# A change to a kernel

A Trainium2 kernel in raw Bass. Each change is traced through the code before it is run; then its result is given, and at the end why.

## The inputs

From the reference program:

~~~python
D_MODEL = 1024
BATCH = 1
SEQ = 1024
DEPTH = 1
N_META = 16
GLA_WIDTH = D_MODEL // 2
GLA_HEADS = 4
GLA_DV = GLA_WIDTH // GLA_HEADS
GLA_DK = GLA_DV // 2
GLA_QK = GLA_HEADS * GLA_DK
GATE_RANK = 16
GATE_NORM = 16.0
CHUNK = 64
SUB = 16
CONV_CH = D_MODEL - GLA_WIDTH
CONV_K = 3
D_FF = 4 * D_MODEL
EPS = 1e-6
PROJ_SIZES = (GLA_QK, GLA_QK, GLA_WIDTH, GLA_WIDTH, GATE_RANK, CONV_CH, CONV_CH, CONV_CH)
PROJ_WIDTH = 2 * GLA_QK + 2 * GLA_WIDTH + GATE_RANK + 3 * CONV_CH
_first_inputs = first_inputs
_narrow_inputs = first_inputs
HEAD_DIM = 64
W_FOX = (D_MODEL * 3 // 8) // HEAD_DIM * HEAD_DIM
N_HEADS_FOX = W_FOX // HEAD_DIM
CONV_CH_2 = D_MODEL // 4
W_DIL = D_MODEL - W_FOX - CONV_CH_2
N_HEADS_DIL = W_DIL // HEAD_DIM
DILATION_PAIRS = ((128, 1), (512, 4), (2048, 16))
CONV_K_2 = 31
FFN_CONV_K = 3
D_FF_2 = ((8 * D_MODEL // 3 + 127) // 128) * 128
Q_BLOCK = 128
OFF_QA = 0
OFF_KA = OFF_QA + W_FOX
OFF_VA = OFF_KA + W_FOX
OFF_FA = OFF_VA + W_FOX
def setup_inputs(seed=0):
    out = dict(first_inputs(seed))
    for name, value in second_inputs(seed + 1).items():
        if name != "x":
            out[name + "_2"] = value
    for name, value in third_inputs(seed + 2).items():
        if name != "x":
            out[name + "_3"] = value
    return out
def setup_inputs(seed=0):
    import zlib
    import numpy as np
    out = dict(_drawn_inputs(seed))
    spreads = {}
    factors = {'norm1_pre_3': 3.638, 'norm1_post_3': 3.91, 'b_pool_3': 3.636}
    for name, (base, spread) in spreads.items():
        noise = np.random.default_rng([zlib.crc32(name.encode()), seed]).standard_normal(out[name].shape)
        drawn = base * np.exp(spread * noise) if base else spread * noise
        out[name] = jnp.asarray(drawn.astype(out[name].dtype))
    for name, factor in factors.items():
        out[name] = (out[name] * factor).astype(out[name].dtype)
    return out
~~~

## The kernel

This version passes the check below. Parts that the changes do not touch are left out, as marked.

~~~python
from contextlib import ExitStack
import numpy as np
import concourse.bass as bass
from concourse import mybir
F = mybir.dt.float32
R = mybir.dt.float32r
BF = mybir.dt.bfloat16
U8 = mybir.dt.uint8
ALU = mybir.AluOpType
ACT = mybir.ActivationFunctionType
AX = mybir.AxisListType
MUL, ADD, SUB, MAX, MIN = ALU.mult, ALU.add, ALU.subtract, ALU.max, ALU.min
P = 128
S = 1024
# ... lines 15 to 21 left out
DN = {"up": "dn", "fa1_": "fa2_", "fup": "fdn"}
UP = {dn: t for t, dn in DN.items()}
NQ = {"up": 16, "fa1_": 16, "fup": 22}
ORD = {"up": 2, "fa1_": 3, "fup": 2}
SZ = {"up": [8, 4, 4, 8, 8], "fa1_": [8, 4, 4, 8, 8], "fup": [8, 8, 6]}
FST = {t: [sum(z[:g]) for g in range(len(z))] for t, z in SZ.items()}
# ... lines 28 to 37 stand in the diff
NEG = -1e30
W2 = 6
COLS = {}
def _columns():
    at = 0
# ... lines 43 to 53 left out
        self.sem, self.step, self.n, self.at = sem, step, 0, {}
    def inc(self, *names):
        self.n += self.step
        for name in names:
            assert self.at.get(name, self.n) == self.n, name
            self.at[name] = self.n
        return self.sem, self.step
# ... lines 61 to 67 left out
    def wait_ge(self, sem, value):
        if value > self.passed.get(sem.name, 0):
            self.passed[sem.name] = value
            self.e.wait_ge(sem, value)
# ... lines 72 to 80 left out
def v3(ap, n):
    return ap.rearrange("p (a b) -> p a b", a=n)
def half(hf):
    return slice(512 * hf, 512 * hf + 512)
def blk(c):
    return slice(P * c, P * c + P)
def stream(d):
# ... lines 88 to 96 left out
        plan(f"cb{m}", d["w_in"][12 + m])
    def phases(up, dn, t):
# ... lines 99 to 104 stand in the diff
        plan(f"wo{m}", d["w_out"][m])
    phases("w_up", "w_down", "up")
# ... lines 107 to 140 left out
def sub(ap, li):
    w, lo = (2 * LEVELS[li], LEVELS[li]) if li < 7 else (2, li - 7)
# ... lines 143 to 173 left out
def build(nc, d, out):
    ctx = ExitStack()
    with ctx:
# ... lines 177 to 179 left out
        XO, HO = base, base + 32768
        GO = HO + 65536
        WO = GO + 65536
        RO = WO + 24576
        TO = RO + 4096
        CO = TO + 12288
        def at(name, off, shape, dt=F):
            return nc.alloc_sbuf_tensor_at(name, list(shape), dt, offset=off)
# ... lines 188 to 194 left out
        def unit(name, region, n, shape, dt=F):
            return at(name, region + 4096 * n, shape, dt)
        X = at("X", XO, [P, 8, S])
        HH, HL = at("HH", HO, [P, 8, S], R), at("HL", HO + 32768, [P, 8, S], R)
        GH, GL = at("GH", GO, [P, 8, S], R), at("GL", GO + 32768, [P, 8, S], R)
# ... lines 200 to 203 left out
        T = [at(f"T{i}", TO + 4096 * i, [P, S]) for i in range(3)]
        ps = [ctx.enter_context(nc.psum_tensor(f"ps{i}", [P, 1024], F)) for i in range(3)]
        misc = ctx.enter_context(nc.psum_tensor("ps3", [P, 1024], F))
# ... lines 207 to 240 left out
        Q, K, B = (unit(n, GO, i, [P, 2, S]) for n, i in (("Q", 0), ("K", 2), ("B", 4)))
        V, D, AT = unit("V", GO, 6, [P, 8, 512]), unit("D", GO, 10, [P, 2, S]), unit("AT", GO, 12, [P, 4, S])
        XL = [unit("XL0", XO, 0, [P, 2, S]), unit("XL1", XO, 2, [P, 2, S])]
# ... lines 244 to 309 left out
        widx = {name: i for i, (name, ap, sp_) in enumerate(wl)}
# ... lines 311 to 317 left out
        HXF, HF, GF = unit("HXF", HO, 0, [P, 8, S]), unit("HF", HO, 8, [P, 8, S]), unit("GF", GO, 8, [P, 8, S])
        OAT = {"p4": GO, "p7": GO + 16384, "p5": GO + 32768, "p6": GO + 49152}
        OH = {p: at(f"OH{p}", OAT[p], [P, 4, 512], R) for p in OAT}
        OL = {p: at(f"OL{p}", OAT[p] + 8192, [P, 4, 512], R) for p in OAT}
        OF = {p: at(f"OF{p}", OAT[p] + 8192, [P, 4, 512]) for p in OAT}
        AR = [T[1], RT, T[2]]
# ... lines 324 to 330 stand in the diff
            if name == "fa2_4_7":
                return HL[:, 0, :]
            if name in SPLIT:
# ... lines 334 to 343 left out
        def part(t, n, p):
            a, b = pair_of(t, n)
            if p in ("p5", "p6", "p3"):
                i = ("p5", "p6", "p3").index(p) + 3 * (n % 2)
                return (HXF[:, i, half(1)], HH[:, i, half(1)]) if i < 4 else (HF[:, i - 4, half(1)], HL[:, i - 4, half(1)])
            name, h = {"p1": (a, 0), "p2": (a, 1), "p7": (b, 0), "p4": (b, 1)}[p]
            return raw_of(name)[:, half(h)], wlo_of(name)[:, half(h)]
# ... lines 351 to 356 stand in the diff
            k, h = {"p1": (k, 0), "p2": (k + 4, 0), "p3": (k + 4, 1)}[p]
            return HH[:, k, half(h)], HL[:, k, half(h)]
        WAS = {t: [x for x in (tile_name(t, f) for f in range(2 * ORD[t])) if x in ridx][-2:] for t in DN}
        def corners(t, n):
            xz, yw = ps[slot[t + " xz"]], ps[slot[t + " yw"]]
            return xz[:, half(0)], xz[:, half(1)], yw[:, half(0)], yw[:, half(1)]
# ... lines 363 to 375 stand in the diff
            return dma["h0" if ORD[t] == 2 else "h2"](f"{t}h 28" if ORD[t] == 2 else f"{t}h 30")
        def spilled(t, f):
            return dma[f"h{f % 4}"](f"{t}h {f}")
# ... lines 379 to 383 left out
        def following(t, n):
            return widx["{}{}_{}".format(DN[t], *divmod(n + 1, 8))]
# ... lines 386 to 388 left out
        slot = {}
# ... lines 390 to 420 left out
        def freed(g):
            for c in (dv, ac):
                if "free " + g in c.at:
                    return c("free " + g)
            return dv("free " + g)
# ... lines 426 to 448 left out
        def tensor(e):
# ... lines 450 to 452 left out
            held = [None] * 3
            turn = [0]
# ... lines 455 to 470 left out
            def weights(name, nk, m=P):
                lo = [wlo_of(name)[:, m * k:m * k + m] for k in range(nk)]
# ... lines 473 to 475 left out
            def begin(name, hi, lo, toks, nk, k0=0, m=P, ks=None, between=None):
                whi_, wlo_ = weights(name, nk, m)
                o_ = take(name)
# ... lines 479 to 511 left out
            def halves(names, hi, lo, toks, nk, k0=0, between=None, along=False):
                parts = []
                for hf in range(2):
                    order = [(n, k) for k in range(4) for n in (0, 1)] + [(2, k) for k in range(4)] if along and hf == 0 else []
                    order += [(n, k) for k in range(len(order) // 3, nk) for n in range(len(names))] if along else [(n, k) for n in range(len(names)) for k in range(nk)]
                    for n, k in order:
# ... lines 518 to 520 left out
                        o_, whi_, wlo_ = parts[n]
# ... lines 522 to 530 left out
            def fast(t, n):
                bx, bz, by, bw = corners(t, n)
                bank = {"p1": bx, "p2": bx, "p5": bz, "p3": bz, "p6": by, "p7": by, "p4": bw}
                for j, p in enumerate(PARTS):
                    q.wait_ge(*po(f"{t}lo {n} {p}"))
# ... lines 536 to 541 left out
                    elif n > ORD[t]:
                        q.wait_ge(*ac(f"fupc11a {n - 1}") if (t, p) == ("fup", "p1") else dv({"p1": f"{t}c11 {n - 1}", "p5": f"{t}c12a {n - 1}", "p6": f"{t}u3 {n - 1}", "p4": f"{t}c21a {n - 1}"}[p]))
                    wh, wl_ = wh_of(t, 7 * (n - ORD[t]) + j), part(t, n, p)[1]
                    for k in range(4):
                        if n == ORD[t] and p in OAT:
                            q.wait_ge(*either(f"{t}o{p[1]}l {k}"))
                        hi, lo = operand(p, k)
                        e.matmul(bank[p], wh[:, blk(k)], hi, start=k == 0 and p not in ("p2", "p7", "p3"), stop=False, skip_group_check=True)
                        e.matmul(bank[p], wh[:, blk(k)], lo, start=False, stop=False, skip_group_check=True)
                        i = e.matmul(bank[p], wl_[:, blk(k)], hi, start=False, stop=k == 3, skip_group_check=True)
# ... lines 552 to 563 stand in the diff
            def sums_half(n, hf, at_, *tok):
                for t in tok:
# ... lines 566 to 616 left out
            def spread(g, r, tok):
                o_ = take(g)
# ... lines 619 to 628 left out
            def turn8(g, src, *tok):
                o_ = take(g)
# ... lines 631 to 641 left out
            def h1(k):
# ... lines 643 to 649 left out
            for m in range(2):
                o_ = take(f"z{m}")
# ... lines 652 to 662 left out
            def fills(name):
                for x in FILL.get(name, ()):
                    a = x[1] if len(x) > 1 else 0
                    if x[0] == "pair":
                        t_ = x[2]
                        g = f"at{a}{t_}"
                        o_ = take(g)
# ... lines 670 to 679 left out
                    elif x[0] == "meta":
                        o_ = take("kdm")
# ... lines 682 to 687 left out
                    elif x[0] == "kv":
                        o_ = take(f"kv{a}")
# ... lines 690 to 701 left out
                    elif x[0] == "front":
                        o_ = take(f"o{a}")
# ... lines 704 to 715 left out
                    elif x[0] == "back":
                        o_ = take(f"oT{a}")
# ... lines 718 to 1022 left out
            def pool_out(m):
                o_ = take(f"yb{m}")
# ... lines 1025 to 1035 left out
            def spatial(m):
                o_ = take(f"sp{m}")
# ... lines 1038 to 1077 left out
                    spread_half("nf", 0, misc, dv("nf r1 h0"))
            job("fa1_3", hhs, hls, lambda k: [], 8, between=lambda k: k == 2 and spread_half("nx", 1, misc, dv("nx r1 h1")))
# ... lines 1080 to 1086 stand in the diff
            for n_, (t_, tok) in enumerate(((T[2], dv("nf acc5 h1")), (T[1], ac("nf sq6 h1")), (T[0], ac("nf sq7 h1")))):
                q.wait_ge(*tok)
# ... lines 1089 to 1092 left out
        def scalar(e):
# ... lines 1094 to 1097 left out
            def highs(upto):
                while todo and widx[todo[0]] <= upto:
                    name = todo.pop(0)
                    q.wait_ge(*dma[f"w{widx[name] % 4}"](name))
                    t = UP.get(name.split("0_")[0])
                    if name == "fa1_0":
                        q.wait_ge(*dv("zu3"))
# ... lines 1105 to 1111 stand in the diff
                        q.wait_ge(*pe(f"{t}{NQ[t] - 1} p3"))
                    elif ridx[name] >= 2:
                        q.wait_ge(*pe(ring[ridx[name] - 2]))
                    e.activation(whi_of(name), v3(raw_of(name), 2) if name in SPLIT else raw_of(name), ACT.Copy).then_inc(*ac.inc("hi " + name))
# ... lines 1116 to 1164 left out
            def high(n, x, dst, *tok, scale=1.0):
                for t in tok:
                    q.wait_ge(*t)
                e.activation(dst, x, ACT.Copy, scale=scale).then_inc(*ac.inc(n))
# ... lines 1169 to 1177 left out
            def fast_hi(t, w):
                n, p = w // 7 + ORD[t], PARTS[w % 7]
                a, b = pair_of(t, n)
                if p in ("p1", "p2"):
                    q.wait_ge(*dma[f"w{widx[a] % 4}"](a))
                elif p == "p4":
                    q.wait_ge(*dma[f"w{widx[b] % 4}"](b))
                else:
                    q.wait_ge(*either(f"{t}s{p[1]} {n}"))
                if w > 3:
                    q.wait_ge(*pe(f"{t}{(w - 4) // 7 + ORD[t]} {PARTS[(w - 4) % 7]}"))
                else:
                    q.wait_ge(*pe(WAS[t][w // 2]))
                e.activation(wh_of(t, w), part(t, n, p)[0], ACT.Copy).then_inc(*ac.inc(f"{t}hi {n} {p}"))
            def fast_s(t, n):
                q.wait_ge(*pe(f"{t}{n} p1"))
                if t != "fup":
                    q.wait_ge(*spilled(t, earlier(t, n, 1)))
                elif n == ORD[t]:
                    q.wait_ge(*dv("cv1b"))
                elif n == ORD[t] + 1:
                    q.wait_ge(*spilled(t, 1))
                else:
                    q.wait_ge(*dv(f"fupcvb {n - 2}"))
                e.activation(hidden(t, n)[1][:, 1, :], corners(t, n)[0], ACT.Copy).then_inc(*ac.inc(f"{t}s {n}"))
# ... lines 1203 to 1208 left out
                    q.wait_ge(*ac.now())
                e.activation(x, x, ACT.Square).then_inc(*ac.inc(f"{t}sq {f}"))
# ... lines 1211 to 1216 stand in the diff
                m = ORD[t]
                for n in range(m, 16):
                    for j in range(7):
# ... lines 1220 to 1222 left out
                            fast_square(t, n - 1, 1, bias)
                        elif j == 1:
# ... lines 1225 to 1240 stand in the diff
                q.wait_ge(*dv(f"fupc21 {n}" if hf else f"fupc12 {n}"))
                q.wait_ge(*dv(f"fupc22 {n}" if hf else f"fupc11 {n}"))
# ... lines 1243 to 1246 left out
                e.activation(v3(o[:], 2), x, ACT.Identity, scale=col("ffn_w", 3 * f + 2), bias=col("ffn_b", f)).then_inc(*ac.inc(f"fupci{hf} {n}"))
            def conv_out(n):
                q.wait_ge(*dv(f"fupcvb {n}"))
                e.activation(TX, v3(ps[slot["fup cv"]][:], 2), ACT.Copy).then_inc(*ac.inc(f"fupbo {n}"))
# ... lines 1251 to 1336 left out
            def fills(name, only=None):
                for x in FILL.get(name, ()):
# ... lines 1339 to 1353 left out
                    elif x[0] == "front":
                        o_ = ps[slot[f"o{a}"]]
# ... lines 1356 to 1685 left out
            def mixed(m, hf=None):
                h = slice(0, S) if hf is None else half(hf)
                tag = "" if hf is None else f" h{hf}"
                o_ = ps[slot[f"wo3{m}"]][:, h]
# ... lines 1690 to 1745 left out
            def on_last7(m):
                square("nf", m, X[:, m, :], dv(f"fa2_ x4 {m}"), *([spilled("fa1_", f) for f in (28, 29, 30, 31)] if m == 0 else []))
                e.activation(X[:, m, :], X[:, m, :], ACT.Copy, scale=gains[:, 24 + m:25 + m]).then_inc(*ac.inc(f"xg {m}"))
# ... lines 1749 to 1777 left out
            for w in (2, 3):
                fast_hi("fa1_", w)
# ... lines 1780 to 1795 stand in the diff
                    q.wait_ge(*dv(f"fa2_ x4 {m} h{hf}"))
                    q.wait_ge(*dv(f"nf acc{m - 2}" if m < 7 else f"nf acc5 h{hf}"))
                    e.activation(T[(m - 1) % 2][:, h], X[:, m, h], ACT.Square).then_inc(*ac.inc(f"nf sq{m} h{hf}"))
                    e.activation(X[:, m, h], X[:, m, h], ACT.Copy, scale=gains[:, 24 + m:25 + m]).then_inc(*ac.inc(f"xg {m} h{hf}"))
                root_half("nf", hf, 512)
        def vector(e):
            q = Waits(e)
            def tt(o, a, b, op, *names):
                e.tensor_tensor(o, a, b, op).then_inc(*dv.inc(*names))
# ... lines 1805 to 1808 left out
            def by_rt(g, dst, *names):
                q.wait_ge(*pe(g))
                e.tensor_tensor(dst, ps[slot[g]][:], RT[:], MUL).then_inc(*dv.inc("free " + g, *names))
            def low(n, x, g, hi, dst):
                q.wait_ge(*ac(n.replace("hl", "hh")))
                e.scalar_tensor_tensor(out=dst, in0=x, scalar=g, in1=hi.bitcast(F), op0=MUL, op1=SUB).then_inc(*dv.inc(n))
# ... lines 1815 to 1899 left out
            def level(li):
                hsz = LEVELS[li]
                nb = S // (2 * hsz)
                bv, dv_, qv, kv, xv = (t[:].rearrange("p t (n w) -> p (t n) w", w=2 * hsz) for t in (B, D, Q, K, XL[li % 2]))
# ... lines 1904 to 2008 left out
            def to_x(name, m, *names):
                q.wait_ge(*pe(name))
                tt(X[:, m, :], ps[slot[name]][:], X[:, m, :], ADD, "free " + name, *names)
# ... lines 2012 to 2061 left out
            def fast_step(t, n, p, bias):
# ... lines 2063 to 2065 left out
                if p == "p6":
                    q.wait_ge(*ac(f"{t}s {n}"))
                    if n > ORD[t]:
                        q.wait_ge(*spilled(t, earlier(t, n, 0)))
# ... lines 2070 to 2084 left out
                    q.wait_ge(*dv.now())
                    finish(ha[:, 1, :], ha[:, 1, :], 1, bias, f"{t}c12 {n}")
# ... lines 2087 to 2106 stand in the diff
                to_x(f"wo{m}", m, f"x2 {m}")
                if m:
# ... lines 2109 to 2117 left out
            def row_step(n):
                for k in range(8):
                    for f in ADAS[n]:
                        w_, part_ = AR[f % 3][:, blk(k)], misc[:, 512 + P * (f % 4):640 + P * (f % 4)]
                        if k == 0:
                            q.wait_ge(*dma[f"ar{f % 3}"](f"ada{f}"))
                            q.wait_ge(*(dv(f"red ada{f - 4}") if f > 3 else ac("n2 rt")))
                            e.tensor_scalar(part_, w_, SC[:, 0:1], None, MUL).then_inc(*dv.inc(f"row{f} 0"))
# ... lines 2126 to 2471 left out
            def row2_step(n):
                for k in range(8):
                    for f in BROWS[n]:
                        w_, part_ = AR2[f % 4][:, blk(k)], misc[:, 512 + P * (f % 4):640 + P * (f % 4)]
# ... lines 2476 to 2551 left out
            for m in range(4):
# ... lines 2553 to 2565 left out
                for j in range(m + 1):
                    s_ = 1 << j
                    o_ = (a_, b_)[j % 2]
# ... lines 2569 to 2679 left out
            q.wait_ge(*pe("wo37"))
            operands1("fa1_")
# ... lines 2682 to 2689 stand in the diff
                    stt(OF["p6"][:, i, :], X[:, i + 4, half(1)], fc_gain(i + 4), OF["p5"][:, i, :], MUL, SUB, f"fa1_o6f {i}")
                    return
# ... lines 2692 to 2694 left out
            def fresh_low(p, i):
                q.wait_ge(*dv({"p5": f"fa1_o6f {i}", "p6": f"fa1_o7f {i}", "p4": f"fa1_o4f {i}", "p7": f"fa1_o7f {i}"}[p]))
# ... lines 2697 to 2702 left out
            q.wait_ge(*ac("nx rt"))
            for f in (1, 0, 2):
                drain("fa1_", f, True)
# ... lines 2706 to 2710 left out
            drain("fa1_", 3, True)
# ... lines 2712 to 2714 left out
            drain("fa1_", 4, True)
            for i in range(4):
# ... lines 2717 to 2728 stand in the diff
                name = f"fa2_4_{m}"
                q.wait_ge(*pe(name if hf else name + " h0"))
                q.wait_ge(*dv(f"fa2_ x3 {m}"))
# ... lines 2732 to 2762 left out
        def gpsimd(e):
# ... lines 2764 to 2767 left out
            def lows(upto):
                while todo and widx[todo[0]] <= upto:
                    name = todo.pop(0)
                    if name in LOW_V:
                        continue
                    q.wait_ge(*ac("hi " + name))
                    if name in SPLIT:
                        e.tensor_tensor(v3(wlo_of(name), 2), v3(raw_of(name), 2), whi_of(name).bitcast(F), SUB).then_inc(*po.inc("lo " + name))
                        continue
                    e.tensor_tensor(wlo_of(name), raw_of(name), whi_of(name).bitcast(F), SUB).then_inc(*po.inc("lo " + name))
            def behind(name):
                lows(widx[name] + 2)
            def tt(o, a, b, op, *names):
                e.tensor_tensor(o, a, b, op).then_inc(*po.inc(*names))
# ... lines 2782 to 2786 left out
            def low(n, x, hi, dst, tok):
                q.wait_ge(*tok)
                tt(dst, x, hi.bitcast(F), SUB, n)
# ... lines 2790 to 2821 left out
            def row_tile(name, vec, *tok):
                w_ = raw_of(name).rearrange("p (k m) -> p k m", k=8)
                q.wait_ge(*dma[f"w{widx[name] % 4}"](name))
# ... lines 2825 to 2827 left out
            def fast_lo(t, w):
                n, p = w // 7 + ORD[t], PARTS[w % 7]
                x, o = part(t, n, p)
                q.wait_ge(*ac(f"{t}hi {n} {p}"))
                if p in ("p1", "p4", "p5"):
                    q.wait_ge(*either(f"{t}s6 {n}"))
# ... lines 2834 to 2845 stand in the diff
                if n < LAST[t]:
                    lows(following(t, max(1, n)))
# ... lines 2848 to 2917 left out
            lows(widx[tile_name("fup", 2 * ORD["fup"] - 1)])
# ... lines 2919 to 2933 left out
            low("y3l1", UU[:, 1, :], HH[:, 1, :], HL[:, 1, :], ac("y3h1"))
            behind("zu3")
# ... lines 2936 to 2942 stand in the diff
                for k in (0, 1, 3, 4, 6):
# ... lines 2944 to 2946 left out
        def sync(e):
            q = Waits(e)
            w_todo = list(range(len(wl)))
            def load(sem_name, o, i, name):
                e.dma_start(o, i).then_inc(*dma[sem_name].inc(name))
            def loads(upto):
# ... lines 2953 to 2958 stand in the diff
                    dst = raw_of(name)
                    if len(ap.shape) == 3:
                        dst = dst.rearrange("p (k m) -> p k m", k=ap.shape[1])
                    load(f"w{j % 4}", dst, ap, name)
# ... lines 2963 to 2983 left out
            def gates(c):
                if c > 1:
                    q.wait_ge(*po(f"yl c{c - 2}"))
# ... lines 2987 to 2991 left out
            for m in range(4):
                for n in ("cc", "cx", "cb"):
# ... lines 2994 to 3000 left out
                    elif m == 3 and n == "cx":
                        q.wait_ge(*po("yl c7"))
# ... lines 3003 to 3011 left out
                if m < 3:
                    q.wait_ge(*dv(f"yc{m}"))
# ... lines 3014 to 3028 left out
            def reload(t, f, k, up, *tok):
                for x in tok:
# ... lines 3031 to 3036 stand in the diff
                    if t == "fup" and f == 3:
                        spill(t, 0, v3(T[CT[0][1]][:], 2), dv("fups0"))
                    behind(tile_name(t, f))
                    if f and t != "fup":
                        spill(t, f - 1, v3(T[(f - 1) % 3][:], 2), at_of(f"{t}s{f - 1}"))
                if t == "fup":
# ... lines 3043 to 3062 stand in the diff
                    spill(t, z, hidden(t, z)[0], dv(f"fups{z}"))
# ... lines 3064 to 3073 left out
            def row_load(f):
                q.wait_ge(*dv("red ada%d" % (f - 3) if f > 2 else "upc12 15"))
                if f in (0, 2):
                    q.wait_ge(*dma["h1" if f == 0 else "h2"]("uph 29" if f == 0 else "uph 30"))
                load(f"ar{f % 3}", AR[f % 3][:], d["w_ada"][f], f"ada{f}")
            fast_all("up")
            for n in range(40):
                if n > 32:
                    q.wait_ge(*dv(f"dn x4 {n - 33}"))
# ... lines 3083 to 3133 left out
            def row2_load(f):
# ... lines 3135 to 3139 left out
                else:
                    q.wait_ge(*(spilled("fup", late) if f % 4 in (1, 2) else dv(f"fupcvb {late}")))
# ... lines 3142 to 3162 left out
                behind(f"wo3{m}")
            for k in range(8):
# ... lines 3165 to 3174 stand in the diff
            for hf in range(2):
                for k in range(8):
# ... lines 3177 to 3179 left out
        (pe, ac, dv, po), dma = counts(Draft)
# ... lines 3181 to 3183 left out
        (pe, ac, dv, po), dma = counts(Count)
# ... lines 3185 to 3190 left out
        def _(e):
            sync(e)
        @block.scalar
        def _(e):
            scalar(e)
        @block.vector
        def _(e):
            vector(e)
        @block.gpsimd
        def _(e):
            gpsimd(e)
        @block.tensor
        def _(e):
# ... lines 3204 to 3309 left out
~~~

## The check

Each version is built for the chip and then run in the instruction-level simulator with its race detector on. The run must end, and the outputs must be finite and agree with the reference within bounds. A version can fail by a data race, a semaphore race, a deadlock, NaN or inf, wrong values, a read of memory that it has not written, or a refusal by the build. The simulator fills memory that was never written with NaN and refuses most reads of bytes that still belong to an earlier tile. The race detector takes semaphore waits and drains, with what follows from them, as order. Queue order serves between TensorE's matmuls and transposes, except in the row-tile case below; on another engine it does not order a compute instruction's write after an earlier compute instruction's read, whatever the distance. It also counts as data races, when nothing orders them, two engines on one PSUM bank and 32-partition quadrant, reads included; two matmuls from different row tiles of one tiling mode into one bank and quadrant; and two Pool instructions in which different Q7 cores both read or both write the same 16 partitions, the cores being counted from each operand's start partition. A wait on an engine's compute instruction covers its earlier compute instructions. Most reads of SBUF or PSUM bytes last written under another tensor's name are refused, padding included.

## Change 1, to the kernel above

~~~diff
--- before.py
+++ after.py
@@ -28,10 +28,24 @@
 LAST = {t: 8 * len(SZ[t]) - 1 for t in SZ}
 BROWS = [[4]] + [[3 * n + 2, 3 * n + 3, 3 * n + 4] for n in range(1, 14)] + [[]] * 10
 assert sum(BROWS, []) == list(range(4, 44))
+BLOCKS = (((1, 0), (1, 1), 1, (0, 0), None, 0, ((1, 0, 1), (1, 1, -1))),
+          ((1, 1), None, 0, (1, 0), (0, 0), -1, ((0, 0, 1), (1, 0, 1))),
+          ((0, 0), (0, 1), 1, (1, 1), None, 0, ((0, 0, -1), (0, 1, 1))),
+          ((0, 1), (1, 1), -1, (1, 0), (1, 1), 1, ((0, 0, 1),)),
+          ((0, 0), (1, 1), 1, (0, 0), (1, 1), 1, ((0, 0, 1), (1, 1, 1))),
+          ((1, 0), (0, 0), -1, (0, 0), (0, 1), 1, ((1, 1, 1),)),
+          ((0, 0), None, 0, (0, 1), (1, 1), -1, ((0, 1, 1), (1, 1, 1))))
+NK = 12
+NSTEP = len(BLOCKS) * NK
+BORDER = ([(k, j) for a in (0, 2) for k in (0, 1) for j in (a, a + 1)] + [(k, j) for k in range(2, NK - 2) for j in range(4)]
+          + [(k, j) for a in (0, 2) for k in (NK - 2, NK - 1) for j in (a, a + 1)])
+WPLACE = [v % 4 for v in range(NSTEP // 2 - 2)] + [1, 2]
+def writers(i, h):
+    return [b for b in range(len(BLOCKS)) if (i, h) in [o[:2] for o in BLOCKS[b][6]]]
 def tile_name(t, f):
     return f"fup{'ab'[f % 2]}{f // 2}" if t == "fup" else f"{t}{f}"
 FAST = {tile_name(t, f) for t in DN for f in range(2 * ORD[t], 2 * NQ[t])}
-SPLIT = ("dn0_0", "fa2_0_0", "fdn0_0")
+SPLIT = ("dn0_0", "fdn0_0")
 LOW_V = ("fa1_1", "fa1_2", "fa1_3")
 EARLY = ("qa1", "qa2", "ka0", "ka1")
 LEVELS = (64, 32, 16, 8, 4, 2, 1)
@@ -99,6 +113,8 @@
         for f in range(2 * NQ[t]):
             plan(tile_name(t, f), d[up][NQ[t] * (f % 2) + f // 2 if t == "fup" else f])
         for g, z in enumerate(SZ[t]):
+            if t == "fa1_" and g < 4:
+                continue
             for m in range(8):
                 plan(f"{DN[t]}{g}_{m}", d[dn][m, :, FST[t][g] * P:(FST[t][g] + z) * P])
     for m in range(8):
@@ -324,7 +340,15 @@
         TB = [HF[:, 2:4, half(1)], v3(T[1][:], 2), v3(T[2][:], 2), v3(T[0][:], 2)]
         TB2 = [v3(x[:], 2) for x in (RT, T[2], T[1], T[0])]
         AR2 = [T[2], RT, T[1], T[0]]
+        TB3 = [HF[:, 2:4, half(1)], v3(T[0][:], 2), v3(T[1][:], 2), v3(T[2][:], 2)]
         TX = TB[0]
+        GXF = unit("GXF", GO, 0, [P, 8, S])
+        BU = {(0, 0): [GF[:, k // 2, half(k % 2)] for k in range(NK)], (1, 0): [GXF[:, k // 2, half(k % 2)] for k in range(NK)],
+              (1, 1): [HXF[:, k, half(1)] for k in range(4, 8)] + [HF[:, k, half(1)] for k in (4, 5, 6, 7, 0, 1, 2, 3)],
+              (0, 1): [HXF[:, k, half(0)] for k in range(4, 8)] + [HF[:, k, half(0)] for k in range(4, 8)] + [HXF[:, k, half(1)] for k in range(4)]}
+        wplace = (WO, TO + 4096, WO + 8192, RO)
+        WF = [at(f"WF{i}", a, [P, 2048]) for i, a in enumerate(wplace)]
+        WR = [at(f"WR{i}", a, [P, 2048], R) for i, a in enumerate(wplace)]
         hsc = nc.dram_tensor("hsc", (32, P, S), F, kind="Internal").ap()
         def whi_of(name):
             n = int(np.prod(wl[widx[name]][1].shape[1:]))
@@ -351,6 +375,23 @@
         def wh_of(t, w):
             return at_whi[(ridx[WAS[t][0]] + w % 4 // 2) % 2][w % 2]
         at_whi = [[whi[i][:, half(h)] for h in range(2)] for i in range(2)]
+        def wblock(s, x, rounded=False):
+            v, k = divmod(s, 2)
+            return (WR if rounded else WF)[WPLACE[v]][:].rearrange("p (x j k m) -> p x j k m", x=2, j=4, k=2)[:, x, :, k, :]
+        def bring(s):
+            return HH[:, s % 4, half(0)], HL[:, s % 4, half(0)]
+        def bbank(b, j):
+            n = (4 * b + j) % 6
+            return ps[slot[f"S{n // 2}"]][:, half(n % 2)]
+        def btoken(b, j, i, h):
+            name = f"S+ {b} {j} {i}{h}"
+            return ac(name) if name in ac.at else dv(name)
+        def bload_of(l, h, k):
+            return dma[f"hr{k}"](f"S{l}{h} {k}")
+        def wload_of(s):
+            return dma[f"sg{WPLACE[s // 2]}"](f"SW {s // 2}")
+        def gf_sem(k):
+            return f"yc{k}" if k < 4 else f"yl{k - 4}"
         def operand(p, k):
             if p in OAT:
                 return OH[p][:, k, :], OL[p][:, k, :]
@@ -363,13 +404,13 @@
         def rowt(f):
             return (adat2 if f // 2 % 2 else adat)[:, f % 2, :]
         def hidden(t, n):
-            b, i = TB2 if t == "fup" else TB, (n - ORD[t]) % 2
+            b, i = {"fup": TB2, "fa1_": TB3, "up": TB}[t], (n - ORD[t]) % 2
             return b[2 * i], b[2 * i + 1]
         def earlier(t, n, hf):
             m = ORD[t]
             if n > m + 1:
                 return 2 * n - 4 + hf
-            return None if (n, hf) == (m, 0) else max(f for f in range(2 * m) if f % 3 == {(m, 1): 1, (m + 1, 0): 2, (m + 1, 1): 0}[n, hf])
+            return None if (n, hf) == (m, 0) else max(f for f in range(2 * m) if f % 3 == ({(m, 1): 1, (m + 1, 0): 2, (m + 1, 1): 0} if t == "up" else {(m, 1): 0, (m + 1, 0): 1, (m + 1, 1): 2})[n, hf])
         def last_tx(t):
             if t == "fup":
                 return dv("fups21")
@@ -552,12 +593,38 @@
                     freed_ = {"p2": pair_of(t, n)[:1], "p7": pair_of(t, n)[1:]}.get(p, ())
                     i.then_inc(*pe.inc(f"{t}{n} {p}", *freed_))
             def fast_all(t):
-                for g in (" yw", " xz") if t == "fup" else (" xz", " yw"):
+                for g in (" xz", " yw") if t == "up" else (" yw", " xz"):
                     take(t + g)
                 for n in range(ORD[t], NQ[t]):
                     fast(t, n)
                     if (t, n) == ("fup", ORD[t]):
                         take("fup cv")
+            def blocks(t):
+                slot["S1"], slot["S2"] = slot[t + " yw"], slot[t + " xz"]
+                slot["S0"] = 3 - slot["S1"] - slot["S2"]
+                q.wait_ge(*freed(held[slot["S0"]]))
+                for b, (wx, wy, ws, bu, bv, bs, outs) in enumerate(BLOCKS):
+                    for k, j in BORDER:
+                        s = NK * b + k
+                        o_, n = bbank(b, j), 4 * b + j
+                        if k == 0:
+                            if n > 5:
+                                for i, h, sg in BLOCKS[(n - 6) // 4][6]:
+                                    q.wait_ge(*btoken(*divmod(n - 6, 4), i, h))
+                            elif n > 1:
+                                q.wait_ge(*freed(t + (" yw" if n < 4 else " xz")))
+                        q.wait_ge(*dv(f"S lT {s}"))
+                        q.wait_ge(*po(f"S lW {s}"))
+                        (hi, lo), wh, wl_ = bring(s), wblock(s, 1, True)[:, j, :], wblock(s, 0, True)[:, j, :]
+                        e.matmul(o_, wh, hi, start=k == 0, stop=False, skip_group_check=True)
+                        e.matmul(o_, wh, lo, start=False, stop=False, skip_group_check=True)
+                        i_ = e.matmul(o_, wl_, hi, start=False, stop=k == NK - 1, skip_group_check=True)
+                        done_ = ([f"S {s}"] if j == 3 else []) + ([f"SM {b} {j // 2}"] if k == NK - 1 and j % 2 else [])
+                        if done_:
+                            i_.then_inc(*pe.inc(*done_))
+                for n in range(3):
+                    held[slot[f"S{n}"]] = f"S{n}"
+                turn[0] = slot["S2"]
             def down(t, n):
                 g, j = divmod(n, 8)
                 job(f"{DN[t]}{g}_{j}", hhs if g % 2 else ghs, hls if g % 2 else gls, lambda k: [either(f"{DN[t]}l {FST[t][g] + k}")], SZ[t][g])
@@ -1080,7 +1147,8 @@
             for f in range(4, 2 * ORD["fa1_"]):
                 job(f"fa1_{f}", hhs, hls, lambda k: [], 8)
             fast_all("fa1_")
-            for n in range(37):
+            blocks("fa1_")
+            for n in range(32, 37):
                 down("fa1_", n)
             halves(["fa2_4_5", "fa2_4_6", "fa2_4_7"], ghs, gls, lambda k, hf: [either(f"fa2_l {24 + k}")], 8, between=tail)
             q.wait_ge(*ac("nf sd h0"))
@@ -1105,7 +1173,9 @@
                     elif name in ("wo37", "fa1_3"):
                         q.wait_ge(*pe("sp3"))
                     elif name == "fa2_4_7":
-                        q.wait_ge(*pe("fa2_3_7"))
+                        q.wait_ge(*pe(f"S {NSTEP - 1}"))
+                    elif name in ("fa2_4_0", "fa2_4_1"):
+                        q.wait_ge(*pe("fa1_15 p3"))
                     elif name in SPLIT:
                         q.wait_ge(*pe(f"{t}{NQ[t] - 2} p6"))
                     elif t and name[-3:] in ("0_1", "0_2"):
@@ -1211,6 +1281,39 @@
             def high_down(t, f, k, up):
                 x, o = (HF, HH) if up else (GF, GH)
                 high(f"{DN[t]}h {f}", x[:, k, :], o[:, k, :], dma[f"hr{k if up else 8 + k}"](f"{t}hr {f}"))
+            def block_copy(s):
+                b, k = divmod(s, NK)
+                x = BLOCKS[b][4] or BLOCKS[b][3]
+                q.wait_ge(*bload_of(*x, k))
+                q.wait_ge(*(dv(f"S lT {s - 2}") if s > 1 else ac("nx rt")))
+                e.activation(misc[:, half(s % 2)], BU[x][k], ACT.Copy).then_inc(*ac.inc(f"S cp {s}"))
+            def block_highs(s):
+                b, k = divmod(s, NK)
+                wx, wy, ws, bu, bv, bs, outs = BLOCKS[b]
+                if bv:
+                    q.wait_ge(*dv(f"S sT {s}"))
+                q.wait_ge(*pe(f"S {s - 4}" if s > 3 else "fa1_15 p1"))
+                e.activation(bring(s)[0], misc[:, half(s % 2)] if bv else BU[bu][k], ACT.Copy).then_inc(*ac.inc(f"S hT {s}"))
+                q.wait_ge(*(po(f"S sW {s}") if wy else wload_of(s)))
+                e.activation(wblock(s, 1, True), wblock(s, 0), ACT.Copy).then_inc(*ac.inc(f"S hW {s}"))
+            def block_out(b, part_):
+                for i, h, sg in BLOCKS[b][6]:
+                    if b == writers(i, h)[0] and sg > 0:
+                        for j in (2 * part_, 2 * part_ + 1):
+                            q.wait_ge(*pe(f"SM {b} {part_}"))
+                            q.wait_ge(*dma[f"x{4 * i + j}"]("spill2"))
+                            e.activation(X[:, 4 * i + j, half(h)], bbank(b, j), ACT.Copy).then_inc(*ac.inc(f"S+ {b} {j} {i}{h}"))
+            def block_step(s):
+                if s + 1 < NSTEP:
+                    block_copy(s + 1)
+                block_highs(s)
+                if s > NK and s % NK in (2, 3):
+                    block_out(s // NK - 1, s % NK - 2)
+                if s > 65 and s % 2 == 0 and s < 82:
+                    k = (s - 66) // 2
+                    high(f"fa2_h {24 + k}", GF[:, k, :], GH[:, k, :], dma[gf_sem(k)](f"fa1_hr {24 + k}"), dv(f"S sT {4 * NK - 1}"))
+                if s == 81:
+                    highs(widx["fa2_4_0"])
             def fast_all(t, bias=None):
                 for w in range(0 if t == "up" else 4, 4):
                     fast_hi(t, w)
@@ -1225,16 +1328,23 @@
                             fast_s(t, n)
                             if n > m:
                                 fast_square(t, n - 1, 0, bias)
-                        if (n, j) == (15, 1):
+                        if t == "fa1_":
+                            if (n, j) == (15, 3):
+                                block_copy(0)
+                            elif n == 15 and j > 3:
+                                block_step(j - 4)
+                        elif (n, j) == (15, 1):
                             highs(following(t, -1))
                         elif (n, j) == (15, 4):
                             for k in range(8):
                                 q.wait_ge(*pe(f"{t}15 p4" if k < 4 else f"{t}15 p7"))
                                 high_down(t, k, k, 0)
-                highs(following(t, 0))
+                if t == "up":
+                    highs(following(t, 0))
                 fast_square(t, 15, 1, bias)
                 fast_square(t, 15, 0, bias)
-                highs(following(t, 1))
+                if t == "up":
+                    highs(following(t, 1))
             def conv_in(n, hf):
                 x, f = hidden("fup", n)[hf], NPAIR * hf + n
                 o = ps[slot["fup cv"]]
@@ -1780,16 +1890,12 @@
             relu(5)
             fa1_square(5)
             fast_all("fa1_", bias7)
-            for n in range(40):
-                g, j = divmod(n, 8)
+            for s in range(3, NSTEP):
+                block_step(s)
+            for n in range(32, 40):
                 down("fa1_", n)
-                if g == 0:
-                    q.wait_ge(*pe(f"fa2_0_{j}"))
-                    q.wait_ge(*dma[f"x{j}"]("spill2"))
-                    q.wait_ge(*dv("nx acc7 h1"))
-                    e.activation(X[:, j, :], ps[slot[f"fa2_0_{j}"]][:], ACT.Copy).then_inc(*ac.inc(f"fa2_ x0 {j}", f"free fa2_0_{j}"))
-                elif g == 4 and 0 < j < 6:
-                    on_last7(j - 1)
+                if 32 < n < 38:
+                    on_last7(n - 33)
             for hf in range(2):
                 h = half(hf)
                 for m in (5, 6, 7):
@@ -2087,20 +2193,69 @@
             def low_down(t, k):
                 q.wait_ge(*ac(f"{DN[t]}h {k}"))
                 tt(GL[:, k, :], GF[:, k, :], GH[:, k, :].bitcast(F), SUB, f"{DN[t]}l {k}")
+            def block_sum(s):
+                b, k = divmod(s, NK)
+                wx, wy, ws, bu, bv, bs, outs = BLOCKS[b]
+                if bv:
+                    q.wait_ge(*ac(f"S cp {s}"))
+                    q.wait_ge(*bload_of(*bu, k))
+                    tt(misc[:, half(s % 2)], BU[bu][k], misc[:, half(s % 2)], ADD if bs > 0 else SUB, f"S sT {s}")
+            def block_low(s):
+                hi, lo = bring(s)
+                q.wait_ge(*pe(f"S {s - 4}" if s > 3 else "fa1_15 p1"))
+                q.wait_ge(*ac(f"S cp {s}"))
+                q.wait_ge(*ac(f"S hT {s}"))
+                tt(lo, misc[:, half(s % 2)], hi.bitcast(F), SUB, f"S lT {s}")
+            def block_out(b, part_):
+                q.wait_ge(*pe(f"SM {b} {part_}"))
+                for j in (2 * part_, 2 * part_ + 1):
+                    for i, h, sg in BLOCKS[b][6]:
+                        if b == writers(i, h)[0] and sg > 0:
+                            q.wait_ge(*ac(f"S+ {b} {j} {i}{h}"))
+                    for i, h, sg in BLOCKS[b][6]:
+                        x, w = X[:, 4 * i + j, half(h)], writers(i, h)
+                        names = [f"S+ {b} {j} {i}{h}"]
+                        if (b, i, h) in ((6, 0, 1), (6, 1, 1)):
+                            names.append(f"fa2_ x3 {4 * i + j}")
+                        if j in (1, 3) and (b, i, h) == (6, 1, 1):
+                            names.append(f"free S{j // 2}")
+                        elif (b, j) == (5, 3):
+                            names.append("free S2")
+                        if b > w[0]:
+                            q.wait_ge(*btoken(w[w.index(b) - 1], j, i, h))
+                            tt(x, x, bbank(b, j), ADD if sg > 0 else SUB, *names)
+                        elif sg < 0:
+                            q.wait_ge(*dma[f"x{4 * i + j}"]("spill2"))
+                            e.tensor_scalar(x, bbank(b, j), -1.0, None, MUL).then_inc(*dv.inc(*names))
+            def block_step(s):
+                if s < NSTEP:
+                    block_sum(s)
+                if s:
+                    block_low(s - 1)
+                if s > NK and s % NK in (3, 4):
+                    block_out(s // NK - 1, s % NK - 3)
+                if s > 69 and s % 4 == 2:
+                    k = (s - 70) // 4 * 2 + 1
+                    q.wait_ge(*ac(f"fa2_h {24 + k}"))
+                    tt(GL[:, k, :], GF[:, k, :], GH[:, k, :].bitcast(F), SUB, f"fa2_l {24 + k}")
             def fast_all(t, bias=False):
                 for n in range(ORD[t], 16):
                     if n < 15:
                         fast_sums(t, n + 1)
                     fast_step(t, n, "p6", bias)
                     fast_step(t, n, "p7", bias)
-                    if n == 15:
+                    if n == 15 and t == "up":
                         low_down(t, 1)
                     fast_step(t, n, "p2", bias)
-                    if n == 15:
+                    if n == 15 and t == "up":
                         low_down(t, 3)
                         low_down(t, 5)
                         low_down(t, 7)
+                    elif n == 15:
+                        block_step(1)
                     fast_step(t, n, "p4", bias)
+                    if n == 15 and t == "fa1_":
+                        block_step(2)
                     fast_step(t, n, "p3", bias)
             for m in range(8):
                 q.wait_ge(*dma[f"x{m}"]("load2"))
@@ -2682,8 +2837,6 @@
             factors_half("nx", 1)
             def on_last7(m):
                 square_sum("nf", m)
-            def first_copy_x(j):
-                return ac(f"fa2_ x0 {j}")
             def fresh(p, i):
                 if p == "p6":
                     q.wait_ge(*ac(f"fa1_o5f {i}"))
@@ -2717,12 +2870,15 @@
                 fresh_low("p7", i)
             drain("fa1_", 5, True)
             fast_all("fa1_", True)
-            for n in range(8, 40):
-                g, j = divmod(n, 8)
-                q.wait_ge(*(dv(f"fa2_ x{g - 1} {j}") if g > 1 else first_copy_x(j)))
-                if n < 37:
-                    to_x(f"fa2_{g}_{j}", j, f"fa2_ x{g} {j}")
-                if g == 4 and 0 < j < 6:
+            for s in range(3, NSTEP + 1):
+                block_step(s)
+            block_out(6, 0)
+            block_out(6, 1)
+            for j in range(8):
+                q.wait_ge(*dv(f"fa2_ x3 {j}"))
+                if j < 5:
+                    to_x(f"fa2_4_{j}", j, f"fa2_ x4 {j}")
+                if 0 < j < 6:
                     on_last7(j - 1)
             def last_x(m, hf):
                 h = half(hf)
@@ -2834,12 +2990,33 @@
                 elif p in ("p2", "p6"):
                     q.wait_ge(*either(f"{t}s3 {n}"))
                 e.tensor_tensor(o, x, wh_of(t, w).bitcast(F), SUB).then_inc(*po.inc(f"{t}lo {n} {p}"))
+            def block_sum(s):
+                wx, wy, ws = BLOCKS[s // NK][:3]
+                if wy:
+                    q.wait_ge(*wload_of(s))
+                    tt(wblock(s, 0), wblock(s, 0), wblock(s, 1), ADD if ws > 0 else SUB, f"S sW {s}")
+            def block_step(s):
+                if s + 1 < NSTEP:
+                    block_sum(s + 1)
+                q.wait_ge(*ac(f"S hW {s}"))
+                tt(wblock(s, 0, True), wblock(s, 0), wblock(s, 1, True).bitcast(F), SUB, f"S lW {s}")
+                if s in (72, 74, 77, 80):
+                    k = 2 * (72, 74, 77, 80).index(s)
+                    low(f"fa2_l {24 + k}", GF[:, k, :], GH[:, k, :], GL[:, k, :], ac(f"fa2_h {24 + k}"))
+                elif s == 82:
+                    lows(widx["fa2_4_0"])
             def fast_all(t):
                 m = 7 * (NQ[t] - ORD[t])
                 for w in range(m):
-                    if w == m - 3:
+                    if w == m - 3 and t != "fa1_":
                         lows(following(t, -1))
+                    elif w == m - 2 and t == "fa1_":
+                        block_sum(0)
                     fast_lo(t, w)
+                if t == "fa1_":
+                    for s in range(NSTEP):
+                        block_step(s)
+                    return
                 for k in (0, 2, 4, 6):
                     low(f"{DN[t]}l {k}", GF[:, k, :], GH[:, k, :], GL[:, k, :], ac(f"{DN[t]}h {k}"))
             def down(t, n):
@@ -2936,7 +3113,7 @@
             lows(widx["fa1_0"])
             lows(widx[pair_of("fa1_", ORD["fa1_"] - 1)[1]])
             fast_all("fa1_")
-            for n in range(40):
+            for n in range(32, 40):
                 down("fa1_", n)
             for hf in range(2):
                 h = half(hf)
@@ -2953,6 +3130,8 @@
                 while w_todo and w_todo[0] <= upto:
                     j = w_todo.pop(0)
                     name, ap, sp_ = wl[j]
+                    if name in ("fa2_4_0", "fa2_4_1", "fa2_4_2", "fa2_4_3"):
+                        q.wait_ge(*pe("S 73" if name < "fa2_4_2" else f"S {NSTEP - 1}"))
                     if j >= 4:
                         n0, _, sp0 = wl[j - 4]
                         q.wait_ge(*(pe(n0) if sp0 else dv("red " + n0)))
@@ -3031,6 +3210,49 @@
                     q.wait_ge(*x)
                 q.wait_ge(*dma[f"h{f % 4}"](f"{t}h {f}"))
                 load(f"hr{k if up else 8 + k}", (HF if up else GF)[:, k, :], hsc[f], f"{t}hr {f}")
+            def weight_load(v):
+                before = [u for u in range(v) if WPLACE[u] == WPLACE[v]]
+                if before:
+                    q.wait_ge(*pe(f"S {2 * before[-1] + 1}"))
+                elif v == 1:
+                    q.wait_ge(*spilled("fa1_", 28))
+                    q.wait_ge(*spilled("fa1_", 29))
+                elif v == 3:
+                    q.wait_ge(*spilled("fa1_", 31))
+                    q.wait_ge(*dv("fa1_c12 15"))
+                else:
+                    q.wait_ge(*pe("fa1_28" if v == 0 else "fa1_30"))
+                    q.wait_ge(*pe("fa1_29" if v == 0 else "fa1_31"))
+                b, k = divmod(2 * v, NK)
+                for x in BLOCKS[b][:2]:
+                    if x:
+                        y, (i, l) = BLOCKS[b][:2].index(x), x
+                        f = k + NK * l
+                        load(f"sg{WPLACE[v]}", WF[WPLACE[v]][:, 1024 * y:1024 * y + 1024].rearrange("p (j c) -> p j c", j=4),
+                             d["w_fc2"][4 * i:4 * i + 4, :, f * P:(f + 2) * P].rearrange("j p c -> p j c"), f"SW {v}" if y or not BLOCKS[b][1] else f"SW {v} x")
+            def block_load(l, h, k, *tok):
+                for x in tok:
+                    q.wait_ge(*x)
+                f = k + NK * l
+                q.wait_ge(*spilled("fa1_", f))
+                load(f"hr{k}", BU[l, h][k], hsc[f][:, half(h)], f"S{l}{h} {k}")
+            def blocks():
+                for v in range(3, NSTEP // 2):
+                    if v == 41:
+                        loads(widx["fa2_4_1"])
+                    weight_load(v)
+                    for k in (2 * (v - 3) % NK, 2 * (v - 3) % NK + 1):
+                        if v < 9:
+                            block_load(1, 0, k, pe("fa1_15 p7"), ac(f"S cp {k}"))
+                        elif v < 15:
+                            block_load(1, 1, k, pe("fa1_15 p3"), dv(f"S sT {NK + k}"), *([spilled("fa1_", 30)] if k > 9 else []))
+                        elif 26 < v < 33:
+                            block_load(0, 1, k, ac(f"S cp {2 * NK + k}"))
+                    if 31 < v < 40:
+                        k = v - 32
+                        q.wait_ge(*dv(f"S sT {5 * NK + min(2 * k + 1, NK - 1)}"))
+                        q.wait_ge(*spilled("fa1_", 24 + k))
+                        load(gf_sem(k), GF[:, k, :], hsc[24 + k], f"fa1_hr {24 + k}")
             def fast_all(t):
                 m, z = 2 * ORD[t], NQ[t] - 1
                 for f in range(m):
@@ -3043,20 +3265,29 @@
                     spill(t, 1, v3(T[CT[1][1]][:], 2), dv("fups1"))
                 else:
                     spill(t, m - 1, v3(T[(m - 1) % 3][:], 2), at_of(f"{t}s{m - 1}"))
+                limit = widx["fa1_31" if t == "fa1_" else f"{DN[t]}0_3"]
                 for n in range(ORD[t], z + 1):
-                    loads(min(widx[tile_name(t, 0)] + 2 * n + 4, widx[f"{DN[t]}0_3"]))
-                    loads(min(widx[tile_name(t, 0)] + 2 * n + 5, widx[f"{DN[t]}0_3"]))
+                    loads(min(widx[tile_name(t, 0)] + 2 * n + 4, limit))
+                    loads(min(widx[tile_name(t, 0)] + 2 * n + 5, limit))
+                    if (t, n) == ("fa1_", z):
+                        weight_load(0)
+                        for k in range(4):
+                            block_load(0, 0, k, pe("fa1_15 p5"))
+                        weight_load(1)
+                        for k in range(4, NK):
+                            block_load(0, 0, k, pe("fa1_15 p5" if k < 8 else "fa1_15 p6"))
+                        weight_load(2)
                     if t == "fup":
                         if n > ORD[t]:
                             spill(t, n - 1, hidden(t, n - 1)[0], dv(f"fups{n - 1}"))
                     else:
                         spill(t, 2 * n + 1, hidden(t, n)[1], ac(f"{t}sq {2 * n + 1}"))
-                    if n == z - 1:
+                    if n == z - 1 and t != "fa1_":
                         for k in range(4):
                             reload(t, k, k, 0, pe(f"{t}{z} p5"))
                     if t != "fup":
                         spill(t, 2 * n, hidden(t, n)[0], ac(f"{t}sq {2 * n}"))
-                    if n == z - 1:
+                    if n == z - 1 and t != "fa1_":
                         for k in range(4, 8):
                             reload(t, k, k, 0, pe(f"{t}{z} p6"))
                 if t == "fup":
@@ -3165,10 +3396,11 @@
                 q.wait_ge(*at_x6(k))
                 load(f"x{k}", xsc[:, k, :], X[:, k, :], "spill2")
             fast_all("fa1_")
-            for n in range(40):
+            blocks()
+            for n in range(32, 40):
                 down("fa1_", n)
                 if n == 33:
-                    q.wait_ge(*pe("fa2_3_7"))
+                    q.wait_ge(*pe(f"S {NSTEP - 1}"))
                     for k in range(8):
                         q.wait_ge(*dma[f"x{k}"]("spill2"))
                         load(f"xr{k}", XR[:, k, :], xsc[:, k, :], f"xr{k}")
~~~

### Trace

1. The diff, hunk by hunk.
- Constants: `BLOCKS` (7 products), `NK = 12`, `NSTEP = 84`, `BORDER`, `WPLACE`, `writers`; `fa2_0_0` leaves `SPLIT`.
- `phases`: `fa2_` groups 0 to 3 leave `wl`.
- New views `TB3`, `GXF`, `BU`; `WF`/`WR` at `WO`, `TO + 4096`, `WO + 8192`, `RO`, 8192 bytes each.
- Helpers `wblock`, `bring`, `bbank`, `btoken`; semaphores `hr0..11`, `sg0..3`, `yc`, `yl`.
- `hidden`, `earlier`: `fa1_` uses `TB3`.
- TensorE: `take` order, `blocks`, `down` from 32.
- ScalarE: new `highs` waits, `block_copy`, `block_highs`, `block_out`, `block_step`; the `x0` copy goes.
- VectorE: `block_sum`, `block_low`, `block_out`, `block_step`; `to_x` for groups 1 to 3 goes.
- GpSimd: `block_sum`, `block_step`.
- Sync: waits in `loads`, `weight_load`, `block_load`, `blocks`; `fa1_` reloads go; the `xr` wait becomes `S 83`.

2. Algebra. Products are (W11+W10)·B10, W11·(B10−B00), (W01+W00)·B11, (W01−W11)·(B10+B11), (W00+W11)·(B00+B11), (W10−W00)·(B00+B01), W00·(B01−B11). C00 = b1 − b2 + b3 + b4 reduces to W00·B00 + W01·B10. C11 = −b0 + b4 + b5 + b6 reduces to W11·B11 + W10·B01. C10 = b0+b4 would be wrong, but `writers(1,0)` is [0, 1], and b0 + b1 carries W11 twice: is the first index i or l? `weight_load` reads `(i, l) = x`, so (1,0) is W10 and (1,1) is W11.

3. Correction to step 2: `BLOCKS[0]` has `bu = (0,0)` and `BLOCKS[2]` has `bu = (1,1)`, so b0 = (W10+W11)·B00. Then C10 = b0 + b1 = W10·B00 + W11·B10, right. C01 = b2 + b6 = W01·B11 + W00·B01, right. C11 = −b0 + b4 + b5 + b6 = W11·B11 + W10·B01, and C00 stands. Operand order: `BU[bu] op misc` with `misc` holding `bv`, and `wblock(s,0) op wblock(s,1)`, match.

4. Space. `WF1` covers T[1], T[2]; `WF3` covers the 4096 bytes at `RO` and T[0]; `WF0`, `WF2` cover `WO` to `WO + 16384`. `TB3` puts hidden(14) in `HF[2:4]` and T[0], hidden(15) in T[1], T[2]. With f = 2n+1 for index 1: T[0] spills as 29, T[1] as 30, T[2] as 31.

5. Does load v = 1 into `WF1` overwrite live data? It waits `spilled 28` and `29`, while hidden(15) lives in T[1], T[2] if `T[i]` sits at `TO + 4096*i`, as printed. `TO + 4096` plus 8192 bytes is exactly T[1] and T[2]. v = 3 (`RO`, T[0]) waits `spilled 31` and `fa1_c12 15`. These waits fit only if the parities are reversed. `i = (n - ORD[t]) % 2` with `ORD["fa1_"] = 3`: n = 14 gives i = 1, n = 15 gives i = 0. So step 4 is corrected: hidden(14) is T[1], T[2] (spills 28, 29), hidden(15) is `HF[2:4]` and T[0] (spills 30, 31). Both waits name the right spills. `BU[1,1]` k = 10, 11 are `HF[:,2]`, `HF[:,3]` half 1 and wait `spilled 30`.

6. `earlier`. n = 3: index 1 is T[0], last plain user f = 3 (f%3 = 0); n = 4: T[1] gives f = 4, T[2] gives f = 5. The new map {0, 1, 2} yields 3, 4, 5.

7. Sync order at z = 15. `weight_load(0)` waits `pe("fa1_28")`, `fa1_29`, released in n = 14. `block_load(0,0,k)` waits `fa1_15 p5`/`p6`, the readers of `OAT` at GO+32768 and GO+49152; k/2 ≤ 1 lies in the p5 region plus `OL p5` at +8192 (k 4 to 7), k 8 to 11 in p6. Spills 28, 29 were issued at n = 14, before `weight_load(1)`. ScalarE `block_step(0)` at j = 4 waits on loads needing only p5; the order of `PARTS` and lines 1220 to 1222 are left out.

8. `misc` ring. `block_copy(s)` waits `S lT s-2`, which itself waited `S hT s-2`, so both readers of that bank are done. `block_sum(s)` waits `S cp s`; `block_highs` waits `S sT s`; `block_low` waits `S hT s`. ScalarE and VectorE never share a bank unordered. Step s = 3: ScalarE `cp 4` needs `lT 2`, issued in VectorE step 3 after `sT 3`, which needs `cp 3`, already issued. No cycle.

9. Ring `bring` against `BORDER`. At k = 0, 1 TensorE runs (0,0), (0,1), (1,0), (1,1), (0,2), (0,3); `S 12` needs n = 6's bank: b = 1, j = 2 waits `btoken(0,0,…)`. ScalarE issues `block_out(0,0)` at s = 14 after `hT 14` (needs `S 10`), `block_out(0,1)` at s = 15 (needs `S 11`, `cp 16` needs `lT 14`). VectorE issues them at steps 15 and 16; step 16 first runs `sT 16`, `lT 15` (needs `S 11`). `cp 16` came in ScalarE step 15. `S 12` is first needed by `hT 16`, after all of these. The chain closes.

10. Weight places. Steps 2v, 2v+1 share `WPLACE[v]`; reloads wait `S 2u+1`. v = 40 follows u = 37, v = 41 follows u = 38 (`S 77`). At v = 41 `loads(fa2_4_1)` waits `S 73`, the last use of place 0 (v = 36). The mapping of `raw_of` to `WO` is left out. In `block_highs` region x = 1 is overwritten after `S sW`, its reader; for blocks without `wy` the load wait covers earlier matmuls. Both loads of one v share a semaphore, but every wait targets the final name; the next use waits for `S 2u+1`.

11. Names. `BU[bu]` is written by DMA under `GF`, `GXF`, `HXF`, `HF` and read under the same names. `wblock(s,0)` is read as `WF` before the `WR` write by the same Pool instruction; k = 0 and k = 1 columns are disjoint. Pool operands all start at partition 0.

12. `BU` reuse. `block_load(1,0,k)` shares `hr{k}` and waits `S cp k`, which waited the earlier load. (1,1) waits `S sT 12+k`, (0,1) waits `S cp 24+k`. `BU[0,0]` is last read in b = 5 as `bu` (`sT 60+k`); the `GF[:,k]` reload waits `sT 60+2k+1`. Its read in b = 4 is earlier on the same engine. `GH` (= `GXF`) is last read in b = 3: the high waits `sT 47`; the b = 1 read precedes it on VectorE. Reload k is issued at v = 32+k after `sT 61+2k`, needed at s = 66+2k, without cycle.

13. X. First writers wait `spill2`; later ones wait `btoken` of the previous writer. (0,0): b1 ScalarE, b2 waits it. VectorE waits ScalarE's bank reads before its own. `x3` is named at b = 6 for (0,1), (1,1); the (1,0) and (0,0) halves were written earlier, and ScalarE's (1,0) write is covered via b1. b = 6 uses n%6 = 0..3, so S0, S1; S2 was last used at b = 5, j = 0, 1, freed at j = 3. The removed wait `nx acc7 h1` is far earlier on VectorE, covered by `S sT`/`lT` waits.

14. T reuse after blocks: `on_last7(0)` squares after `fa2_ x4 0`, which follows `S 83`, so `WR1` (v = 40) and `WR3` readers are done. `WF2` against `whi`: v = 2 waits `fa1_30`, `fa1_31`; where `whi` sits is left out.

15. No printed line shows a fault. The riskiest new access is the load into `WF1` over T[1], T[2], closed by `spilled("fa1_", 28)` and `29`. Residual risk lies in the placement of `whi` and the raw ring. The forecast is a pass.

Verdict before the run: it passes the check (chance of passing: 66 in 100).

### Result

The version passed the check. It also gave the right result on a Trainium2 chip.

## Why change 1 passed

A near version failed with a data race:

~~~text
PsumBankConflict: PSUM bank conflict (core 0): DVE READ(ps1) and the earlier Activation READ(ps1) both use PSUM bank 2, partitions 0-31, and nothing orders them: the earlier instruction is Activation instruction #1499 and engine DVE is only synchronized with Activation instructions through #1497.
Prior Instruction I-4716 : ACT Activation wait:S[d_x4]>=80 out=[dt.float32@X_49_set+4096:[[8192, 128], [1, 512]]] in=[dt.float32@ps1_set:[[1024, 128], [1, 512]], 0, 1, 0] func=ActivationFunctionType.Copy  update:S[act_done]++1
[cut]
~~~

From that version to this one:

~~~diff
--- before.py
+++ after.py
@@ -2211,4 +2211,7 @@
                 for j in (2 * part_, 2 * part_ + 1):
                     for i, h, sg in BLOCKS[b][6]:
+                        if b == writers(i, h)[0] and sg > 0:
+                            q.wait_ge(*ac(f"S+ {b} {j} {i}{h}"))
+                    for i, h, sg in BLOCKS[b][6]:
                         x, w = X[:, 4 * i + j, half(h)], writers(i, h)
                         names = [f"S+ {b} {j} {i}{h}"]
~~~

The tightest place is the emptying of the Strassen banks, where one `bbank(b, j)` is read by two engines. `BLOCKS[0]` has outputs `(1, 0, 1)` and `(1, 1, -1)`. ScalarE copies the bank into the first, and VectorE writes `-1.0` times the same bank into the second. Blocks 1 and 2 split the same way.

The rule comes from the check and from the Trainium skill, "PSUM — Partial Sum Buffer": two engines on one bank and quadrant collide, reads against reads included. The message agrees with it.

The message's Activation instruction writes `X_49_set+4096`, which is `X[:, 4, half(0)]`, so b = 0 and j = 0. The DVE instruction is not printed; it is likely that `tensor_scalar`. In the near version it waited only for `SM 0 0` and `spill2`. VectorE's latest ScalarE wait was then `S hT 14`, from `block_low(14)`. ScalarE issues `hT 14`, `hW 14`, then the copy, which fits #1497, one instruction between, and #1499.

The added loop waits `ac(f"S+ {b} {j} {i}{h}")` for each ScalarE-written output before VectorE reads that bank. The `btoken` waits cannot serve, because they name the previous block's write. The near version on a chip: not run.

The trace in hindsight. Step 13 decided it ("VectorE waits ScalarE's bank reads before its own"), though step 15 ranked the `WF1` load as riskiest.

False steps:
- Step 2, "(W11+W10)·B10": the operand is B00; step 3 corrects it.
- Step 4, "T[0] spills as 29": it spills as 31; step 5 corrects it.
- Step 8, "after `sT 3`": `BLOCKS[0]` has no `bv`, so the first is `sT 12`.
- Step 12, "after `sT 61+2k`": `min(2 * k + 1, NK - 1)` gives 71 for k = 6, 7.
- Step 13, "S2 was last used at b = 5, j = 0, 1": n = 22, 23 give j = 2, 3.

Steps 7, 10 and 14 rested on left-out lines (`PARTS`, `raw_of`, `whi`); the pass settles those.

To carry over. When a change gives one PSUM result to two outputs and splits them between ScalarE and VectorE, check that one engine's read waits on the other's read of that same bank; a wait on the matmul or on the destination's previous writer does not order them.
